# A change to a kernel

A Trainium2 kernel in raw Bass. Each change is traced through the code before it is run; then its result is given, and at the end why.

## The inputs

From the reference program:

~~~python
D_MODEL = 1024
BATCH = 1
SEQ = 256
DEPTH = 2
N_A = DEPTH // 2
N_B = DEPTH - N_A
N_META = 16
A_EXPAND = 128
A_HEADS = D_MODEL // A_EXPAND
A_DV = D_MODEL // A_HEADS
A_CHUNK = 64
B_HEADS = 16
B_HDIM = D_MODEL // B_HEADS
Q_BLOCK = 128
FG_BIAS_INIT = 2.0
D_FF = ((8 * D_MODEL // 3 + 63) // 64) * 64
CONV_W = 3
EPS = 1e-6
N_MIXERS = 2
N_GDN_LAYERS = (DEPTH + N_MIXERS - 1) // N_MIXERS
N_MLA_LAYERS = DEPTH // N_MIXERS
GDN_HEADS = 8
GDN_HEAD_DIM = 128
GDN_KEY_DIM = GDN_HEADS * GDN_HEAD_DIM
GDN_VALUE_DIM = GDN_HEADS * GDN_HEAD_DIM
GDN_CONV = 4
GDN_CHUNK = 64
GDN_IN = 2 * GDN_KEY_DIM + 2 * GDN_VALUE_DIM + 2 * GDN_HEADS
MLA_HEADS = 8
MLA_NOPE = 128
MLA_ROPE = 64
MLA_V = 128
MLA_Q_RANK = 384
MLA_KV_RANK = 256
MLA_IN = MLA_Q_RANK + MLA_KV_RANK + MLA_ROPE
ROPE_THETA = 10000.0
D_FF_2 = ((8 * D_MODEL + 3 * 256 - 1) // (3 * 256)) * 256
N_MOD = 6
_drawn_inputs = setup_inputs
def setup_inputs(seed=0):
    out = dict(first_inputs(seed))
    for name, value in second_inputs(seed + 1).items():
        if name != "x":
            out[name + "_2"] = value
    return out
def setup_inputs(seed=0):
    import zlib
    import numpy as np
    out = dict(_drawn_inputs(seed))
    spreads = {}
    factors = {'ada_b_2': 4.253,
     'norm_mix_g_2': 7.288,
     'norm_ffn_g_2': 5.751,
     'gdn_norm_g_2': 8.0,
     'mla_q_norm_g_2': 8.0,
     'mla_kv_norm_g_2': 8.0,
     'mla_w_uq_2': 2.704}
    for name, (base, spread) in spreads.items():
        noise = np.random.default_rng([zlib.crc32(name.encode()), seed]).standard_normal(out[name].shape)
        drawn = base * np.exp(spread * noise) if base else spread * noise
        out[name] = __import__('jax').numpy.asarray(drawn.astype(out[name].dtype))
    for name, factor in factors.items():
        out[name] = (out[name] * factor).astype(out[name].dtype)
    return out
~~~

## The kernel

This version passes the check below. Parts that the changes do not touch are left out, as marked.

~~~python
from contextlib import ExitStack
import concourse.bass as bass
from concourse import mybir
F32 = mybir.dt.float32
F32R = mybir.dt.float32r
ALU = mybir.AluOpType
ACT = mybir.ActivationFunctionType
AX = mybir.AxisListType
P = 128
D = 1024
KD = D // P
META = 16
SEQ = 256
T1 = META + SEQ
HEADS = 8
FOX_HEADS = 16
FF_TILES = 22
HALF_FF = FF_TILES // 2
CONV_LEAD = 2
EPS = 1e-6
NEG = -1e30
SLOTS = 4
LEAD = 3
# ... lines 24 to 43 left out
MOD_HOSTS, _at = {}, 0
for _name, _n, _every in (("a_in", 16, 2), ("a_out", 4, 1), ("down0", 16, 2), ("kv", 8, 1), ("b_q", 4, 1),
                          ("b_out", 4, 1), ("down1", 16, 2), ("gdn_gate", 4, 1)):
    MOD_HOSTS[_name] = (_at, _every)
# ... lines 48 to 50 left out
class Signal:
    def __init__(self, ctx, nc, name):
        self.sem = ctx.enter_context(nc.semaphore(name))
        self.base = 0
    def at(self, n):
        return self.base + n
    def passed(self, n):
        self.base += n
def fused_model(nc, w, params_d, consts_d, hT_d, c_d, pos_d, out_d):
    with ExitStack() as ctx:
        def sbuf(c, name, shape, dt=F32):
            return c.enter_context(nc.sbuf_tensor(name, shape, dt))
# ... lines 63 to 75 left out
        bank = [ctx.enter_context(nc.psum_tensor(f"bank{i}", [P, 512], F32)) for i in range(8)]
        sigs = {}
        def sig(name):
            if name not in sigs:
                sigs[name] = Signal(ctx, nc, name)
            return sigs[name]
# ... lines 82 to 88 left out
        ident, ones = con("ident"), con("ones")
        raw_loaded = [ctx.enter_context(nc.semaphore(f"raw_loaded{s}")) for s in range(SLOTS)]
        hi_split = sig("hi_split")
        lo_split = sig("lo_split")
        item_done = sig("item_done")
        item_out = sig("item_out")
        starts, at = {}, 0
        for name, n, blocks in STREAM:
# ... lines 97 to 99 left out
        mod_turns = [0, 0]
# ... lines 101 to 104 left out
        def each(eng, lo, hi, body, head=2):
# ... lines 106 to 109 left out
            turns = (hi - i) // SLOTS
# ... lines 111 to 118 left out
        def load(sp, name, r, s):
            first, n, blocks = starts[name]
            if not isinstance(r, int) or r >= SLOTS:
                sp.wait_ge(lo_split.sem, r - (SLOTS - 1))
            sp.dma_start(raw[:, s, 0:blocks * P], w[name][r - first, :, :]).then_inc(raw_loaded[s], 16)
# ... lines 124 to 127 left out
        def mod_load(sp, room, a, s):
            sp.dma_start(room[:, s, :, :], mod_w[a, :, :].rearrange("p (t k) -> p t k", t=2)).then_inc(mod_loaded[s], 16)
        def mod_column(dve, room, a, s, turn):
            dve.wait_ge(mod_loaded[s], (turn + 1) * 16)
            for t in range(2):
                last = dve.tensor_tensor_reduce(out=room[:, s, t, :], in0=room[:, s, t, :], in1=c_row[:, :], scale=1.0,
# ... lines 134 to 138 left out
            d = modf[:, at:at + 2] if isinstance(at, int) else modf[:, bass.ds(at, 2)]
            dve.tensor_tensor(d, mod_sum[:, s, :], par("ada_b", at, 2), ALU.add)
        def split_hi(act, r, s, turn, blocks):
            act.wait_ge(raw_loaded[s], (turn + 1) * 16)
            if not isinstance(r, int) or r >= SLOTS:
                act.wait_ge(item_done.sem, r - (SLOTS - 1))
            act.activation(w_hi[:, s, 0:blocks * P], raw[:, s, 0:blocks * P], ACT.Copy).then_inc(hi_split.sem, 1)
        def split_lo(dve, r, s, turn, blocks):
            dve.wait_ge(hi_split.sem, r + 1)
            dve.tensor_tensor(w_lo[:, s, 0:blocks * P], raw[:, s, 0:blocks * P],
                              w_hi[:, s, 0:blocks * P].bitcast(F32), ALU.subtract).then_inc(lo_split.sem, 1)
        def split_ahead(eng, split, r, s, turn, last, blocks):
            if not isinstance(r, int):
                split(eng, r + LEAD, (s + LEAD) % SLOTS, turn + (s + LEAD) // SLOTS, blocks)
            elif r + LEAD < ring_end:
                split(eng, r + LEAD, (s + LEAD) % SLOTS, turn + (s + LEAD) // SLOTS, item_of(r + LEAD)[3])
        def steps(eng, name, step, head=2):
            first, n, blocks = starts[name]
            cut = max(first, first + n - LEAD)
# ... lines 158 to 188 stand in the diff
                        elif r + ahead < ring_end:
                            load(sp, item_of(r + ahead)[0], r + ahead, (s + ahead) % SLOTS)
                        local = (s - first) % SLOTS
                        if hosts and local % every == 0:
                            a, slot, _ = mod_at(s, turn)
# ... lines 194 to 199 stand in the diff
                        for r in range(SLOTS, ahead):
                            load(sp, name, r, r % SLOTS)
                    cut = max(first, first + n - ahead)
# ... lines 203 to 210 stand in the diff
                            split_ahead(act, split_hi, r, s, turn, first + n, blocks)
                        if act_out:
                            act_out(act, r - first, (s - first) % SLOTS, lambda t: where(r, s, t))
                        if not early:
                            split_ahead(act, split_hi, r, s, turn, first + n, blocks)
                        if act_late:
                            act_late(act, r - first, (s - first) % SLOTS, lambda t: where(r, s, t))
                    if entry:
                        entry.act(act)
# ... lines 220 to 227 stand in the diff
                            split_ahead(dve, split_lo, r, s, turn, first + n, blocks)
                        local = (s - first) % SLOTS
                        if hosts and local % every == 0:
                            mod_column(dve, room, *mod_at(s, turn))
                        if dve_out:
                            dve_out(dve, r - first, (s - first) % SLOTS, lambda t: where(r, s, t))
                        if not early:
                            split_ahead(dve, split_lo, r, s, turn, first + n, blocks)
                        if dve_late:
                            dve_late(dve, r - first, (s - first) % SLOTS, lambda t: where(r, s, t))
# ... lines 238 to 258 stand in the diff
                        for t in range(tiles):
                            o = where(r, s, t)[:, 0:width]
                            for k in range(k_tiles):
                                b = slice((t * k_tiles + k) * P, (t * k_tiles + k + 1) * P)
                                xk = k0 + k
                                begin = xk == 0
# ... lines 265 to 270 stand in the diff
                                                 stop=end)
                        last.then_inc(item_done.sem, 1)
                        local = (s - first) % SLOTS
                        j = r - first
                        if sums and halves and local % 2 == 0 and (not isinstance(r, int) or j >= 2):
                            at = turn * (SLOTS // 2) + (s - first - 2) // 2
                            add_up(at, (local // 2 + 1) % 2)
                        if sums and not halves and j >= 1:
                            for t in range(tiles):
# ... lines 280 to 286 stand in the diff
                    each(pe, first, first + n, step, head)
# ... lines 288 to 302 stand in the diff
            def out(act, j, s, where):
                if halves and s % 2 == 0:
                    return
                item_ready(act, name, j)
                far = not isinstance(j, int) or j >= 4 or (not halves and j >= 2)
                if far:
                    back = (j - 1) // 2 - 1 if halves else (j - 1) * tiles
                    act.wait_ge(branch_summed.sem, branch_summed.at(back))
                for t in range(tiles):
                    at = (j - 1) // 2 if halves else j * tiles + t
                    d = work[:, at, cols[0]:cols[1]] if isinstance(at, int) else work[:, bass.ds(at, 1), cols[0]:cols[1]]
                    act.activation(d, where(t)[:, 0:width], ACT.Copy)
                    slot = s // 2 if halves else j % 2 * 2 + t
                    last = act.activation(squares[:, slot, 0:width], where(t)[:, 0:width], ACT.Square)
# ... lines 317 to 323 stand in the diff
        def copy_out(name, tiles, dst, tile0, width, func=ACT.Copy, scale=1.0):
            def out(act, j, s, where):
                item_ready(act, name, j)
                for t in range(tiles):
                    at = j * tiles + (tile0 + t)
                    d = dst[:, at, 0:width] if isinstance(at, int) else dst[:, bass.ds(at, 1), 0:width]
                    last = act.activation(d, where(t)[:, 0:width], func, scale=scale)
                last.then_inc(item_out.sem, 1)
            return out
        class NormEntry:
            def __init__(self, src, n, cols, gain, x_hi, x_lo, shift=None, residual=None, stats=True, count=D,
                         act_first=None, dve_first=None, act_then=None, dve_then=None):
                names = ("std_made", "rstd_made", "weighed", "h_added", "squared", "summed", "x_made", "x_high",
                         "x_split")
                std_made, rstd_made, weighed, h_added, squared, summed, x_made, x_high, x_split = map(sig, names)
                c0, c1 = cols
# ... lines 340 to 348 left out
                def act(act):
                    if normed:
                        act.activation(std[:, c0:c1], bank[7][:, 0:c1 - c0], ACT.Sqrt, scale=1.0 / D,
                                       bias=eps_col[:, 0:1]).then_inc(std_made.sem, 1)
                    if stats:
# ... lines 354 to 360 left out
                        act.activation(std[:, c0:c1], bank[6][:, 0:c1 - c0], ACT.Sqrt, scale=1.0 / count,
# ... lines 362 to 430 left out
            def passed(self):
                for s_, n_ in self.counts:
                    s_.passed(n_)
        class HeadNormEntry:
            def __init__(self, o, n, width, gain, gate, x_hi, x_lo, head_sq):
# ... lines 436 to 440 left out
                def act(act):
                    def high_part(k):
                        act.wait_ge(normed.sem, normed.at(k + 1))
                        act.activation(x_hi[:, k, 0:width], work[:, k, 0:width], ACT.Copy).then_inc(high.sem, 1)
# ... lines 445 to 457 left out
                def pool(pool):
                    for k in range(n):
                        pool.tensor_tensor(work[:, k, 0:width], o[:, k, :], gate(k), ALU.mult).then_inc(gated.sem, 1)
# ... lines 461 to 482 left out
            def passed(self):
                for s_, n_ in self.counts:
                    s_.passed(n_)
# ... lines 486 to 488 left out
        with nc.Block() as block:
            @block.sync
            def _(sp):
                sp.dma_start(h[:, :, :], hT_d).then_inc(h_in.sem, 16)
                sp.dma_start(params[:, :], params_d).then_inc(params_in.sem, 16)
                sp.dma_start(consts[:, :], consts_d).then_inc(consts_in.sem, 16)
                for r in range(LEAD):
                    load(sp, "a_in", r, r % SLOTS)
                sp.dma_start(c_row[:, :], c_d).then_inc(c_in.sem, 16)
                load(sp, "a_in", LEAD, LEAD)
            @block.vector
            def _(dve):
                dve.memset(eps_col[:, :], EPS)
            @block.scalar
            def _(act):
                act.wait_ge(h_in.sem, 16)
            @block.tensor
            def _(pe):
                pe.wait_ge(consts_in.sem, 16)
# ... lines 508 to 510 left out
                def _(dve):
                    for layer in range(2):
                        for part, gains in ((1, "norm_mix"), (4, "norm_ffn")):
                            dve.scalar_tensor_tensor(mod[:, layer, part, :], mod[:, layer, part, :], 1.0,
                                                     par(gains, layer * KD, KD), ALU.add, ALU.mult)
        gain1 = lambda layer, i: (lambda k: par("gains", (4 * layer + i) * KD + k))
        def up_product(layer, x_hi, x_lo, a_hi, a_lo, cols, up, conv, phase, entry):
            lead = 0 if cols[0] == 0 else CONV_LEAD * conv
            width_in = cols[1] - cols[0]
            width = width_in - lead
# ... lines 521 to 523 left out
            tapped, conved, silued, multiplied, high, halved = (sig("tapped"), sig("conved"), sig("silued"),
                                                                sig("multiplied"), sig("a_high"), sig("a_split"))
            first, n, _ = starts[up]
            taps = 4 if conv else 0
            def act_out(act, j, s, where):
                item_ready(act, up, j)
                if not conv:
                    return
                if not isinstance(j, int) or j >= 2:
                    act.wait_ge(multiplied.sem, multiplied.at(j - 1))
                for t, dst in ((0, gate), (1, value)):
                    act.activation(dst[:, s % 2, :], where(t)[:, lead:width_in], ACT.Copy,
                                   scale=par("conv", j + ((layer * 3 + 2) * 2 + t) * FF_TILES)).then_inc(tapped.sem, 1)
            def dve_out(dve, j, s, where):
                if not conv:
                    return
                for tap in (1, 0):
                    back = 2 - tap
                    skip = max(0, back - lead)
                    for t, dst in ((0, gate), (1, value)):
                        if tap == 1:
                            dve.wait_ge(tapped.sem, tapped.at(j * 2 + (t + 1)))
                        else:
                            dve.wait_ge(conved.sem, conved.at(j * 4 + (t + 1)))
                        d = dst[:, s % 2, skip:width]
                        last = dve.scalar_tensor_tensor(
                            d, where(t)[:, lead + skip - back:width_in - back],
                            par("conv", j + ((layer * 3 + tap) * 2 + t) * FF_TILES), d, ALU.mult, ALU.add)
                        last.then_inc(conved.sem, 1)
            def act_late(act, j, s, where):
                if conv:
                    act.wait_ge(conved.sem, conved.at(j * 4 + 3))
                if not isinstance(j, int) or j >= 2:
                    act.wait_ge(multiplied.sem, multiplied.at(j - 1))
                src = gate[:, s % 2, :] if conv else where(0)[:, 0:width]
                act.activation(act_s[:, s % 2, :], src, ACT.Silu).then_inc(silued.sem, 1)
            def dve_late(dve, j, s, where):
                dve.wait_ge(silued.sem, silued.at(j + 1))
                if conv:
                    dve.wait_ge(conved.sem, conved.at(j * 4 + 4))
                if not isinstance(j, int) or j >= 2:
                    dve.wait_ge(halved.sem, halved.at(j - 1))
                src = value[:, s % 2, :] if conv else where(1)[:, 0:width]
                dve.tensor_tensor(prod[:, s % 2, :], act_s[:, s % 2, :], src, ALU.mult).then_inc(multiplied.sem, 1)
            def pool_out(pool, j, s):
                pool.wait_ge(multiplied.sem, multiplied.at(j + 1))
                hi = a_hi[:, j, :] if isinstance(j, int) else a_hi[:, bass.ds(j, 1), :]
                lo = a_lo[:, j, :] if isinstance(j, int) else a_lo[:, bass.ds(j, 1), :]
                pool.tensor_copy(hi, prod[:, s % 2, :]).then_inc(high.sem, 1)
                pool.wait_ge(high.sem, high.at(j + 1))
                pool.tensor_tensor(lo, prod[:, s % 2, :], hi.bitcast(F32), ALU.subtract).then_inc(halved.sem, 1)
            prod = sbuf(phase, f"prod_{up}", [P, 2, width])
            if conv:
                def dve_conv(dve, j, s, where):
# ... lines 578 to 605 stand in the diff
                x_hi, x_lo = sbuf(phase, "x_hi_a", [P, KD, T1], F32R), sbuf(phase, "x_lo_a", [P, KD, T1], F32R)
                def first_high(act):
                    split_hi(act, 0, 0, 0, starts["a_in"][2])
                def high_then(act):
                    for r in range(1, LEAD):
                        split_hi(act, r, r, 0, starts["a_in"][2])
                    act.wait_ge(c_in.sem, 16)
                    act.activation(c_row[:, :], c_row[:, :], ACT.Silu).then_inc(c_ready.sem, 1)
                def first_low(dve):
                    dve.wait_ge(params_in.sem, 16)
                    split_lo(dve, 0, 0, 0, starts["a_in"][2])
                def low_then(dve):
                    for r in range(1, LEAD):
# ... lines 619 to 622 left out
                def a_in_out(act, j, s, where):
                    item_ready(act, "a_in", j)
                    for t in range(2):
                        at = j * 2 + t
                        d = qfig[:, at, :] if isinstance(at, int) else qfig[:, bass.ds(at, 1), :]
                        last = act.activation(d, where(t)[:, 0:T1], ACT.Copy)
                    last.then_inc(item_out.sem, 1)
                product("a_in", 2, KD, x_hi, x_lo, (0, T1), act_out=a_in_out, entry=entry)
            q, f, v, g = (qfig[:, i * KD:(i + 1) * KD, :] for i in range(4))
            hgrn2(nc, sbuf, sig, bank, q, f, v, g, work, par, con, ident)
            with ExitStack() as phase:
                x_hi, x_lo = sbuf(phase, "x_hi_b", [P, KD, T1], F32R), sbuf(phase, "x_lo_b", [P, KD, T1], F32R)
                entry = HeadNormEntry(v, HEADS, T1, lambda k: par("head_norm", k), lambda k: g[:, k, :], x_hi, x_lo, q)
                product("a_out", 2, KD, x_hi, x_lo, (0, T1), entry=entry, sums=(0, T1), sqrt_next=True)
        def ffn_layer(layer, cols, gain, up, down, residual, conv, shift=None):
            width = cols[1] - cols[0] - (CONV_LEAD if conv and cols[0] else 0)
            out = (cols[1] - width, cols[1])
            with ExitStack() as phase:
                a_hi = sbuf(phase, f"a_hi_{up}", [P, FF_TILES, width], F32R)
                a_lo = sbuf(phase, f"a_lo_{up}", [P, FF_TILES, width], F32R)
                with ExitStack() as inner:
                    x_hi = sbuf(inner, f"x_hi_{up}", [P, KD, T1], F32R)
# ... lines 645 to 652 stand in the diff
        with ExitStack() as outer:
            kv = sbuf(outer, "kv", [P, 2 * KD, T1])
            qf = sbuf(outer, "q_fox", [P, KD, T1])
            zf = sbuf(outer, "zf", [P, T1])
            with ExitStack() as phase:
                x_hi, x_lo = sbuf(phase, "x_hi_c", [P, KD, T1], F32R), sbuf(phase, "x_lo_c", [P, KD, T1], F32R)
                entry = NormEntry(lambda k: h[:, k, :], KD, (0, T1), lambda k: par("kv_norm", k), x_hi, x_lo,
                                  residual=(gain1(0, 3), True))
                product("kv", 2, KD, x_hi, x_lo, (0, T1), act_out=copy_out("kv", 2, kv, 0, T1), entry=entry)
                def fg_out(act, j, s, where):
                    item_ready(act, "fg", j)
                    act.activation(zf[0:FOX_HEADS, :], where(0)[0:FOX_HEADS, 0:T1], ACT.Identity,
                                   bias=par("fg_b", p1=FOX_HEADS)).then_inc(item_out.sem, 1)
                product("fg", 1, KD, x_hi, x_lo, (0, T1), act_out=fg_out)
                entry = NormEntry(lambda k: h[:, k, :], KD, (0, T1), gain1(1, 0), x_hi, x_lo, stats=False)
                product("b_q", 2, KD, x_hi, x_lo, (0, T1), act_out=copy_out("b_q", 2, qf, 0, T1, scale=0.125), entry=entry)
            with ExitStack() as phase:
                v_tok = sbuf(phase, "v_tok", [P, 3, D])
# ... lines 671 to 683 left out
            with ExitStack() as phase:
                x_hi, x_lo = sbuf(phase, "x_hi_d", [P, KD, T1], F32R), sbuf(phase, "x_lo_d", [P, KD, T1], F32R)
                entry = NormEntry(lambda k: qf[:, k, late[0]:late[1]], KD, late, None, x_hi, x_lo, stats=False)
                product("b_out", 2, KD, x_hi, x_lo, late, entry=entry, sums=late, sqrt_next=True)
# ... lines 688 to 690 left out
        with ExitStack() as outer:
            qkvg = sbuf(outer, "qkvg", [P, 4 * HEADS, SEQ])
            ab = sbuf(outer, "ab", [P, SEQ])
            with ExitStack() as phase:
# ... lines 695 to 699 left out
                def ab_out(act, j, s, where):
                    item_ready(act, "gdn_ab", j)
                    act.activation(ab[:, :], where(0)[:, 0:SEQ], ACT.Copy).then_inc(item_out.sem, 1)
# ... lines 703 to 713 left out
        with ExitStack() as outer:
# ... lines 715 to 719 left out
            with ExitStack() as phase:
# ... lines 721 to 723 left out
                product("mla_in", 2, KD, x_hi, x_lo, real, act_out=copy_out("mla_in", 2, latent, 0, SEQ), entry=entry,
                        sqrt_next=True)
# ... lines 726 to 729 left out
                entry = NormEntry(lambda k: latent[:, 3 + k, :], 2, whole, lambda k: par("kv_norm2", k), x_hi, x_lo,
                                  count=2 * P)
# ... lines 732 to 752 left out
        entry = NormEntry(lambda k: h[:, k, META:T1], KD, real, lambda k: par("final", k), None, None,
                          residual=(modcol(1, 5), False))
        stored = sig("stored")
        with nc.Block() as block:
            @block.scalar
            def _(act):
                entry.act(act)
            @block.vector
            def _(dve):
                entry.dve(dve)
            @block.tensor
            def _(pe):
                entry.pe(pe)
            @block.sync
            def _(sp):
                for k in range(KD):
                    sp.wait_ge(entry.made.sem, entry.made.at(k + 1))
                    sp.dma_start(out_d[:, k, :], work[:, k, META:T1]).then_inc(stored.sem, 16)
                sp.wait_ge(stored.sem, KD * 16)
def hgrn2(nc, sbuf, sig, bank, q, f, v, g, k, par, con, ident):
    real = (META, T1)
    tiles = [(0, META), (META, P), (META + P, P)]
    n_chunks = SEQ // 64
    with ExitStack() as scope:
# ... lines 777 to 781 left out
        sigmoided, silued = sig("f_sigmoided"), sig("g_silued")
# ... lines 783 to 796 left out
        with nc.Block() as block:
            @block.scalar
            def _(act):
# ... lines 800 to 818 left out
                for i in range(HEADS + behind + 2):
# ... lines 820 to 829 left out
                    if i >= HEADS + 2:
                        pair = slice((i - HEADS - 2) * 2, (i - HEADS - 1) * 2)
                        act.activation(g[:, pair, :], g[:, pair, :], ACT.Silu).then_inc(silued.sem, 1)
# ... lines 833 to 959 left out
            def _(act):
                act.activation(t[:, 0, :], z, ACT.Abs).then_inc(a_step.sem, 1)
                act.wait_ge(a_step.sem, a_step.at(1))
                act.activation(t[:, 0, :], t[:, 0, :], ACT.Exp, scale=-1.0).then_inc(a_step.sem, 1)
                act.wait_ge(a_step.sem, a_step.at(2))
                act.activation(t[:, 0, :], t[:, 0, :], ACT.Ln, bias=1.0).then_inc(a_step.sem, 1)
            @block.vector
            def _(dve):
                dve.wait_ge(a_step.sem, a_step.at(3))
                dve.scalar_tensor_tensor(t[:, 1, :], z, 0.0, t[:, 0, :], ALU.min, ALU.subtract).then_inc(c_step.sem, 1)
                dve.wait_ge(c_step.sem, c_step.at(1))
                dve.tensor_tensor_scan(t[:, 2, :], con("ones_row", p1=n), t[:, 1, :], 0.0, ALU.mult,
                                       ALU.add).then_inc(c_step.sem, 1)
                dve.wait_ge(c_step.sem, c_step.at(2))
                dve.tensor_scalar(neg_c[:, :], t[:, 2, :], -1.0, None, ALU.mult)
                dve.wait_ge(c_turned.sem, c_turned.at(1))
                dve.tensor_copy(c_tok[0:META, 0, :], bank[0][0:META, 0:n])
                dve.tensor_copy(c_tok[:, 1:3, :], bank[0][:, n:3 * n].rearrange("p (x c) -> p x c", x=2))
            @block.tensor
            def _(pe):
                pe.wait_ge(c_step.sem, c_step.at(2))
                for x, (t0, m) in enumerate(((0, META), (META, P), (META + P, P))):
                    last = pe.transpose(bank[0][0:m, x * n:(x + 1) * n], t[:, 2, t0:t0 + m], ident[0:n, 0:n])
                last.then_inc(c_turned.sem, 1)
# ... lines 984 to 990 left out
        def _(pe):
            for t in range(n_tiles):
                if t >= 4:
                    pe.wait_ge(copied.sem, copied.at(t - 3))
                for x, (t0, n) in enumerate(chunks):
                    last = pe.transpose(bank[t % 4][0:n, x * P:(x + 1) * P], src(t)[:, t0:t0 + n], ident)
                last.then_inc(turned.sem, 1)
        @block.scalar
        def _(act):
            for t in range(n_tiles):
                act.wait_ge(turned.sem, turned.at(t + 1))
                x = 0
                if chunks[0][1] < P:
                    n = chunks[0][1]
                    act.activation(dst[0:n, 0, t * P:(t + 1) * P], bank[t % 4][0:n, 0:P], ACT.Copy)
                    x = 1
                act.activation(dst[:, x:len(chunks), t * P:(t + 1) * P],
                               bank[t % 4][:, x * P:len(chunks) * P].rearrange("p (x c) -> p x c", c=P),
                               ACT.Copy).then_inc(copied.sem, 1)
    turned.passed(n_tiles)
    copied.passed(n_tiles)
def attention(nc, sbuf, sig, bank, name, n_heads, dv, chunks, logits, v_tok, out, con, ident, row_add=None):
    width = chunks[-1][0] + chunks[-1][1]
    nt = len(chunks)
    offs = [sum(q0 + qn for q0, qn in chunks[:x]) for x in range(nt)]
    cols = offs[-1] + width
    full = [y for y in range(nt) if chunks[y][1] == P]
    per = P // dv
    pt_off, at = {}, 0
# ... lines 1020 to 1029 left out
    with ExitStack() as scope:
# ... lines 1031 to 1041 left out
        with nc.Block() as block:
# ... lines 1043 to 1106 left out
            def _(act):
                for i in range(n_heads + 3):
# ... lines 1109 to 1126 left out
                    if i >= 3 and (i - 3) % per == per - 1:
                        t = (i - 3) // per
                        act.wait_ge(pv_done.sem, pv_done.at(i - 2))
                        act.activation(out[:, t, 0:width], bank[6 + t % 2][:, 0:width], ACT.Copy).then_inc(pv_out.sem, 1)
# ... lines 1131 to 1134 left out
def gdn_in_product(sig, starts, product, item_ready, item_out, x_hi, x_lo, real, qkvg, u, par, entry):
    tapped, conved, silued = sig("tapped"), sig("conved"), sig("silued")
    n = starts["gdn_qkv"][1]
    def act_out(act, j, s, where):
        item_ready(act, "gdn_qkv", j)
        if not isinstance(j, int) or j >= 2:
            act.wait_ge(silued.sem, silued.at(j * 2 - 2))
        for t in range(2):
            act.activation(u[:, 2 * (s % 2) + t, :], where(t)[:, 0:SEQ], ACT.Copy,
                           scale=par("gdn_conv", j * 8 + (t * 4 + 3))).then_inc(tapped.sem, 1)
    def dve_out(dve, j, s, where):
        for tap in (2, 1, 0):
            back = 3 - tap
            for t in range(2):
                if tap == 2:
                    dve.wait_ge(tapped.sem, tapped.at(j * 2 + (t + 1)))
                else:
                    dve.wait_ge(conved.sem, conved.at(j * 6 + (2 * (1 - tap) + t + 1)))
                d = u[:, 2 * (s % 2) + t, back:SEQ]
                dve.scalar_tensor_tensor(d, where(t)[:, 0:SEQ - back], par("gdn_conv", j * 8 + (t * 4 + tap)), d,
                                         ALU.mult, ALU.add).then_inc(conved.sem, 1)
        dve.wait_ge(conved.sem, conved.at(j * 6 + 6))
        dve.sem_inc(item_out.sem, 1)
    def act_late(act, j, s, where):
        for t in range(2):
            act.wait_ge(conved.sem, conved.at(j * 6 + (5 + t)))
            at = j * 2 + t
            d = qkvg[:, at, :] if isinstance(at, int) else qkvg[:, bass.ds(at, 1), :]
            act.activation(d, u[:, 2 * (s % 2) + t, :], ACT.Silu).then_inc(silued.sem, 1)
    product("gdn_qkv", 2, KD, x_hi, x_lo, real, act_out=act_out, dve_out=dve_out, act_late=act_late, entry=entry,
            signals=(("tapped", 2 * n), ("conved", 6 * n), ("silued", 2 * n)))
    def gate_out(act, j, s, where):
# ... lines 1167 to 1171 left out
        last.then_inc(item_out.sem, 1)
    product("gdn_gate", 2, KD, x_hi, x_lo, real, act_out=gate_out)
def delta_rule(nc, sbuf, sig, bank, qkvg, ab, work, par, con, ident, ones, eps_col):
    H, C = HEADS, P
    q, k, v = qkvg[:, 0:H, :], qkvg[:, H:2 * H, :], qkvg[:, 2 * H:3 * H, :]
    with ExitStack() as scope:
        rows = sbuf(scope, "gate_rows", [P, SEQ])
        tok = sbuf(scope, "gate_tok", [P, 2, P])
        both = sbuf(scope, "coupling_inverse", [P, 2, 2 * H, C])
# ... lines 1181 to 1184 left out
        with ExitStack() as inner:
            t = sbuf(inner, "gate_room", [H, 6, SEQ])
            neg_a = sbuf(inner, "neg_a", [H, 1])
            sq = both[:, :, :, :].rearrange("p a (h x) c -> p a h (x c)", x=2)
# ... lines 1189 to 1191 left out
            with nc.Block() as block:
                @block.gpsimd
                def _(pool):
                    pool.memset(rows[:, :], 0.0).then_inc(z_step.sem, 1)
                @block.scalar
                def _(act):
                    for a, x in enumerate((q, k)):
                        act.activation(sq[:, a, :, :], x, ACT.Square).then_inc(squared.sem, 1)
# ... lines 1200 to 1209 left out
                    for h in range(H):
                        act.wait_ge(summed.sem, summed.at(h + 1))
                        o = bank[h][:, 0:2 * SEQ].rearrange("p (a t) -> p a t", a=2)
                        act.activation(sq[:, :, h, :], o, ACT.Ln, bias=eps_col[:, 0:1]).then_inc(logged.sem, 1)
                    for h in range(H):
                        act.wait_ge(logged.sem, logged.at(h + 1))
                        act.activation(sq[:, :, h, :], sq[:, :, h, :], ACT.Exp, scale=-0.5).then_inc(ready.sem, 1)
# ... lines 1217 to 1249 left out
                def _(pe):
                    pe.wait_ge(squared.sem, squared.at(2))
                    for h in range(H):
                        for a in range(2):
                            last = pe.matmul(bank[h][:, a * SEQ:(a + 1) * SEQ], ones, sq[:, a, h, :], start=True,
                                             stop=True)
                        last.then_inc(summed.sem, 1)
                    pe.wait_ge(logged.sem, logged.at(H))
                    pe.wait_ge(rows_ready.sem, rows_ready.at(1))
                    for x in range(2):
                        last = pe.transpose(bank[6][:, x * P:(x + 1) * P], rows[:, x * C:(x + 1) * C], ident)
                    last.then_inc(rows_turned.sem, 1)
# ... lines 1262 to 1359 left out
                def _(pool):
                    for l in range(levels):
                        for g in range(groups):
                            if l == 1:
                                pool.wait_ge(updated.sem, updated.at(g + 1))
                            elif l:
                                pool.wait_ge(lo_t.sem, lo_t.at((l - 2) * groups + g + 1))
                            u = slice(4 * g, 4 * g + 4)
                            pool.tensor_tensor(Lo[:, u, :], LT[:, u, :],
                                               con("levels", l * P, P).unsqueeze(1).broadcast_to([P, 4, P]),
                                               ALU.mult).then_inc(masked.sem, 1)
# ... lines 1371 to 1475 left out
                def _(act):
                    for i in range(H + 3):
                        if i < H:
                            act.wait_ge(r1.sem, r1.at(i + 1))
                            act.activation(vn0[:, i, :], bank[i % 2][:, 0:P], ACT.Copy).then_inc(r1_out.sem, 1)
                            act.activation(wT[:, i, :], bank[i % 2][:, P:2 * P], ACT.Copy,
                                           scale=-1.0).then_inc(r1_out.sem, 1)
                        if 1 <= i <= H:
                            act.wait_ge(r2.sem, r2.at(i))
                            act.activation(S1[:, i - 1, :], bank[2 + (i - 1) % 2][:, 0:P],
                                           ACT.Copy).then_inc(r2_out.sem, 1)
                @block.vector
                def _(dve):
                    for i in range(2, H + 3):
                        if i <= H + 1:
                            h = i - 2
                            dve.wait_ge(r3.sem, r3.at(h + 1))
                            dve.tensor_copy(vn1[:, h, :], bank[4 + h % 2][:, 0:P]).then_inc(r3_out.sem, 1)
                        if i >= 3:
                            h = i - 3
                            dve.wait_ge(r4.sem, r4.at(h + 1))
                            dve.tensor_copy(q[:, h, :], bank[6 + h % 2][:, 0:2 * C]).then_inc(r4_out.sem, 1)
            for s, n in ((r1, H), (r1_out, 2 * H), (r2, H), (r2_out, H), (r3, H), (r3_out, H), (r4, H), (r4_out, H)):
                s.passed(n)
def rope_angles(nc, sbuf, sig, sin_cos, pos_d, con):
# ... lines 1501 to 1506 left out
    with ExitStack() as scope:
        pos = sbuf(scope, "positions", [P, SEQ], mybir.dt.int32)
        a = sbuf(scope, "angles", [P, 4, SEQ])
        with nc.Block() as block:
            @block.sync
            def _(sp):
                sp.dma_start(pos[:, :], pos_d).then_inc(pos_in.sem, 16)
            @block.vector
            def _(dve):
                count = [0]
                def then(ins):
                    count[0] += 1
                    ins.then_inc(step.sem, 1)
                    dve.wait_ge(step.sem, step.at(count[0]))
                dve.wait_ge(pos_in.sem, pos_in.at(16))
                ang, turns, s, c = (a[:, i, :] for i in range(4))
# ... lines 1523 to 1534 left out
            def _(act):
                act.wait_ge(step.sem, step.at(11))
                act.activation(sin_cos[:, 0, :], a[:, 2, :], ACT.Sin)
                act.activation(sin_cos[:, 1, :], a[:, 3, :], ACT.Sin)
        pos_in.passed(16)
        step.passed(11)
def rotate(nc, sbuf, sig, bank, parts, sin_cos, con):
    rotated, sined, cosined, summed = sig("rotated"), sig("sined"), sig("cosined"), sig("rope_summed")
    tiles = [(part, t) for part, n in parts for t in range(n)]
# ... lines 1544 to 1547 left out
            def _(pe):
                for i, (x, t) in enumerate(tiles):
                    pe.matmul(bank[i][:, 0:SEQ], con("rotate"), x[:, t, :], start=True, stop=True).then_inc(rotated.sem, 1)
            @block.vector
            def _(dve):
                for i, (x, t) in enumerate(tiles):
                    dve.wait_ge(rotated.sem, rotated.at(i + 1))
                    dve.tensor_tensor(other[:, i, :], bank[i][:, 0:SEQ], sin_cos[:, 0, :], ALU.mult).then_inc(sined.sem, 1)
                    dve.tensor_tensor(x[:, t, :], x[:, t, :], sin_cos[:, 1, :], ALU.mult).then_inc(cosined.sem, 1)
                    dve.wait_ge(sined.sem, sined.at(i + 1))
                    dve.wait_ge(cosined.sem, cosined.at(i + 1))
                    dve.tensor_tensor(x[:, t, :], x[:, t, :], other[:, i, :], ALU.add).then_inc(summed.sem, 1)
# ... lines 1560 to 1581 left out
    both = np.stack([fa.reshape(D, FF_TILES, P), fb.reshape(D, FF_TILES, P)], axis=2)
# ... lines 1583 to 1617 left out
    def put(name, v, at=0):
# ... lines 1619 to 1684 left out
~~~

## The check

Each version is built for the chip and then run in the instruction-level simulator with its race detector on. The run must end, and the outputs must be finite and agree with the reference within bounds. A version can fail by a data race, a semaphore race, a deadlock, NaN or inf, wrong values, a read of memory that it has not written, or a refusal by the build. The simulator fills memory that was never written with NaN and refuses most reads of bytes that still belong to an earlier tile. The race detector takes semaphore waits and drains, with what follows from them, as order. Queue order serves between TensorE's matmuls and transposes, except in the row-tile case below; on another engine it does not order a compute instruction's write after an earlier compute instruction's read, whatever the distance. It also counts as data races, when nothing orders them, two engines on one PSUM bank and 32-partition quadrant, reads included; two matmuls from different row tiles of one tiling mode into one bank and quadrant; and two Pool instructions in which different Q7 cores both read or both write the same 16 partitions, the cores being counted from each operand's start partition. A wait on an engine's compute instruction covers its earlier compute instructions. Most reads of SBUF or PSUM bytes last written under another tensor's name are refused, padding included.

## Change 1, to the kernel above

~~~diff
--- before.py
+++ after.py
@@ -158,31 +158,31 @@
             each(eng, first, cut, step, head)
             for r in range(cut, first + n):
                 step(r, r % SLOTS, r // SLOTS)
-        def product(name, tiles, k_tiles, x_hi, x_lo, cols, act_out=None, dve_out=None, pool_out=None, halves=False,
-                    signals=(), dve_late=None, act_late=None, entry=None, sums=None, sqrt_next=False):
-            first, n, blocks = starts[name]
-            width = cols[1] - cols[0]
-            def where(r, s, t):
-                if halves:
-                    return bank[((s - first) % SLOTS) // 2]
-                return bank[4 * (s % 2) + t]
-            mod_first, every = MOD_HOSTS.get(name, (0, 0))
-            hosts = n // every if every else 0
-            ahead = LEAD + SLOTS
-            with ExitStack() as inner, nc.Block() as block:
-                if hosts:
-                    room = sbuf(inner, f"mod_w_{name}", [P, 2, 2, D])
+        class Product:
+            def __init__(self, name, tiles, k_tiles, x_hi, x_lo, cols, act_out=None, dve_out=None, pool_out=None,
+                         halves=False, signals=(), dve_late=None, act_late=None, entry=None, sums=None,
+                         sqrt_next=False, room=None, room_free=None, squares=None, x_ready=None):
+                first, n, blocks = starts[name]
+                width = cols[1] - cols[0]
+                def where(r, s, t):
+                    if halves:
+                        return bank[((s - first) % SLOTS) // 2]
+                    return bank[4 * (s % 2) + t]
+                mod_first, every = MOD_HOSTS.get(name, (0, 0))
+                hosts = n // every if every else 0
+                ahead = LEAD + SLOTS
+                turns0 = list(mod_turns)
+                for i in range(2):
+                    mod_turns[i] += (hosts + 1 - i) // 2
                 if sums:
-                    act_out = branch_out(name, tiles, sums, sbuf(inner, f"branch_sq_{name}", [P, 4, T1]), halves)
-                    sq = act_out.squares
+                    act_out = branch_out(name, tiles, sums, squares, halves)
                 head = 4 if sums else 2
                 def mod_at(s, turn):
                     slot = (s - first) % SLOTS // every % 2
                     i = turn * (SLOTS // every) + (s - first) // every
                     turns = turn * (SLOTS // every // 2) + (s - first - every * slot) // (2 * every)
-                    return i + mod_first, slot, turns + mod_turns[slot]
-                @block.sync
-                def _(sp):
+                    return i + mod_first, slot, turns + turns0[slot]
+                def sync(sp):
                     def step(r, s, turn):
                         if not isinstance(r, int):
                             load(sp, name, r + ahead, (s + ahead) % SLOTS)
@@ -194,6 +194,8 @@
                             if not isinstance(a, int) or a + 2 < mod_first + hosts:
                                 sp.wait_ge(mod_used.sem, a + 1)
                                 mod_load(sp, room, a + 2, slot)
+                    if hosts and room_free:
+                        sp.wait_ge(item_done.sem, room_free)
                     for i in range(min(2, hosts)):
                         mod_load(sp, room, mod_first + i, i)
                     if first == 0:
@@ -203,8 +205,7 @@
                     each(sp, first, cut, step)
                     for r in range(cut, first + n):
                         step(r, r % SLOTS, r // SLOTS)
-                @block.scalar
-                def _(act):
+                def scalar(act):
                     def step(r, s, turn):
                         early = not act_late or isinstance(r, int) and r == first + n - 1
                         if early:
@@ -220,8 +221,7 @@
                     if sqrt_next:
                         act.activation(std[:, 0:1], eps_col[:, 0:1], ACT.Sqrt)
                     steps(act, name, step, head)
-                @block.vector
-                def _(dve):
+                def vector(dve):
                     def step(r, s, turn):
                         early = not act_late or isinstance(r, int) and r == first + n - 1
                         if early:
@@ -238,21 +238,21 @@
                     if entry:
                         entry.dve(dve)
                     steps(dve, name, step)
-                @block.gpsimd
-                def _(pool):
+                def gpsimd(pool):
                     if entry and entry.pool:
                         entry.pool(pool)
                     if pool_out:
                         each(pool, first, first + n,
                              lambda r, s, turn: pool_out(pool, r - first, (s - first) % SLOTS))
-                @block.tensor
-                def _(pe):
+                def tensor(pe):
                     def step(r, s, turn):
                         i = r
                         pe.wait_ge(lo_split.sem, i + 1)
                         if not halves:
                             if not isinstance(i, int) or i >= 2:
                                 pe.wait_ge(item_out.sem, i - 1)
+                        elif isinstance(i, int) and i == first:
+                            pe.wait_ge(item_out.sem, i - 1)
                         elif (s - first) % 2 == 0:
                             pe.wait_ge(item_out.sem, i - 2)
                         k0 = HALF_FF * ((s - first) % 2) if halves else 0
@@ -265,6 +265,8 @@
                                 end = xk == (FF_TILES if halves else k_tiles) - 1
                                 if entry and isinstance(r, int) and r == first and t == 0:
                                     pe.wait_ge(entry.split.sem, entry.split.at(k + 1))
+                                if x_ready and isinstance(r, int) and r <= first + 1:
+                                    pe.wait_ge(x_ready.sem, x_ready.at(xk + 1))
                                 pe.matmul(o, w_hi[:, s, b], x_hi[:, xk, cols[0]:cols[1]], start=begin, stop=False)
                                 pe.matmul(o, w_hi[:, s, b], x_lo[:, xk, cols[0]:cols[1]], start=False, stop=False)
                                 last = pe.matmul(o, w_lo[:, s, b], x_hi[:, xk, cols[0]:cols[1]], start=False,
@@ -280,7 +282,8 @@
                                 add_up((j - 1) * tiles + t, (j - 1) % 2 * 2 + t)
                     def add_up(t, slot):
                         pe.wait_ge(branch_squared.sem, branch_squared.at(t + 1))
-                        pe.matmul(bank[7][:, 0:width], ones, sq[:, slot, 0:width], start=isinstance(t, int) and t == 0,
+                        pe.matmul(bank[7][:, 0:width], ones, squares[:, slot, 0:width],
+                                  start=isinstance(t, int) and t == 0,
                                   stop=isinstance(t, int) and t == KD - 1).then_inc(branch_summed.sem, 1)
                     if entry:
                         entry.pe(pe)
@@ -288,15 +291,46 @@
                     if sums:
                         for t in range(KD - (1 if halves else tiles), KD):
                             add_up(t, 1 if halves else (n - 1) % 2 * 2 + t % 2)
-            for i in range(2):
-                mod_turns[i] += (hosts + 1 - i) // 2
-            if sums:
-                branch_squared.passed(KD)
-                branch_summed.passed(KD)
-            if entry:
-                entry.passed()
-            for name_, count in signals:
-                sig(name_).passed(count)
+                def passed():
+                    if sums:
+                        branch_squared.passed(KD)
+                        branch_summed.passed(KD)
+                    if entry:
+                        entry.passed()
+                    for name_, count in signals:
+                        sig(name_).passed(count)
+                self.sync, self.scalar, self.vector, self.gpsimd, self.tensor = sync, scalar, vector, gpsimd, tensor
+                self.passed = passed
+        def mod_room(scope, name):
+            return sbuf(scope, f"mod_w_{name}", [P, 2, 2, D]) if name in MOD_HOSTS else None
+        def run(*products):
+            with nc.Block() as block:
+                @block.sync
+                def _(sp):
+                    for p in products:
+                        p.sync(sp)
+                @block.scalar
+                def _(act):
+                    for p in products:
+                        p.scalar(act)
+                @block.vector
+                def _(dve):
+                    for p in products:
+                        p.vector(dve)
+                @block.gpsimd
+                def _(pool):
+                    for p in products:
+                        p.gpsimd(pool)
+                @block.tensor
+                def _(pe):
+                    for p in products:
+                        p.tensor(pe)
+            for p in products:
+                p.passed()
+        def product(name, *args, sums=None, **kwargs):
+            with ExitStack() as inner:
+                squares = sbuf(inner, f"branch_sq_{name}", [P, 4, T1]) if sums else None
+                run(Product(name, *args, sums=sums, room=mod_room(inner, name), squares=squares, **kwargs))
         branch_squared, branch_summed = sig("branch_squared"), sig("branch_summed")
         def branch_out(name, tiles, cols, squares, halves):
             width = cols[1] - cols[0]
@@ -317,7 +351,6 @@
                     last.then_inc(branch_squared.sem, 1)
                 act.wait_ge(branch_squared.sem, branch_squared.at((j + 1) // 2 if halves else (j + 1) * tiles))
                 act.sem_inc(item_out.sem, 2 if halves else 1)
-            out.squares = squares
             return out
         def item_ready(eng, name, j):
             eng.wait_ge(item_done.sem, j + (starts[name][0] + 1))
@@ -578,28 +611,31 @@
                     dve_out(dve, j, s, where)
                     dve.wait_ge(conved.sem, conved.at(j * 4 + 4))
                     dve.sem_inc(item_out.sem, 1)
-                product(up, 2, KD, x_hi, x_lo, cols, act_out=act_out, dve_out=dve_conv, pool_out=pool_out,
-                        act_late=act_late, dve_late=dve_late, entry=entry,
-                        signals=(("tapped", 2 * n), ("conved", 4 * n), ("silued", n), ("multiplied", n),
-                                 ("a_high", n), ("a_split", n)))
+                return Product(up, 2, KD, x_hi, x_lo, cols, act_out=act_out, dve_out=dve_conv, pool_out=pool_out,
+                               act_late=act_late, dve_late=dve_late, entry=entry,
+                               signals=(("tapped", 2 * n), ("conved", 4 * n), ("silued", n), ("multiplied", n),
+                                        ("a_high", n), ("a_split", n)))
             else:
                 def dve_plain(dve, j, s, where):
                     dve_late(dve, j, s, where)
                     dve.wait_ge(multiplied.sem, multiplied.at(j + 1))
                     dve.sem_inc(item_out.sem, 1)
-                product(up, 2, KD, x_hi, x_lo, cols, act_out=lambda a, j, s, wh: (act_out(a, j, s, wh),
-                                                                                act_late(a, j, s, wh)),
-                        dve_out=dve_plain, pool_out=pool_out, entry=entry,
-                        signals=(("silued", n), ("multiplied", n), ("a_high", n), ("a_split", n)))
-        def down_product(down, a_hi, a_lo, out, sums):
+                return Product(up, 2, KD, x_hi, x_lo, cols,
+                               act_out=lambda a, j, s, wh: (act_out(a, j, s, wh), act_late(a, j, s, wh)),
+                               dve_out=dve_plain, pool_out=pool_out, entry=entry,
+                               signals=(("silued", n), ("multiplied", n), ("a_high", n), ("a_split", n)))
+        def down_product(down, a_hi, a_lo, out, sums, scope):
             def act_out(act, j, s, where):
                 if s % 2 == 1:
                     item_ready(act, down, j)
                     at = (j - 1) // 2
                     d = work[:, at, out[0]:out[1]] if isinstance(at, int) else work[:, bass.ds(at, 1), out[0]:out[1]]
                     act.activation(d, where(0)[:, 0:out[1] - out[0]], ACT.Copy).then_inc(item_out.sem, 2)
-            product(down, 1, HALF_FF, a_hi, a_lo, (0, out[1] - out[0]), act_out=None if sums else act_out, halves=True,
-                    sums=sums and out, sqrt_next=True)
+            room = mod_room(scope, down)
+            squares = sbuf(scope, f"branch_sq_{down}", [P, 4, T1]) if sums else None
+            return Product(down, 1, HALF_FF, a_hi, a_lo, (0, out[1] - out[0]), act_out=None if sums else act_out,
+                           halves=True, sums=sums and out, sqrt_next=True, squares=squares,
+                           room=room, room_free=starts[down][0], x_ready=sig("a_split"))
         with ExitStack() as outer:
             qfig = sbuf(outer, "qfig", [P, 4 * KD, T1])
             with ExitStack() as phase:
@@ -645,8 +681,9 @@
                     x_lo = sbuf(inner, f"x_lo_{up}", [P, KD, T1], F32R)
                     entry = NormEntry(lambda k: h[:, k, cols[0]:cols[1]], KD, cols, gain, x_hi, x_lo, shift=shift,
                                       residual=residual)
-                    up_product(layer, x_hi, x_lo, a_hi, a_lo, cols, up, conv, inner, entry)
-                down_product(down, a_hi, a_lo, out, sums=bool(conv))
+                    first_part = up_product(layer, x_hi, x_lo, a_hi, a_lo, cols, up, conv, inner, entry)
+                with ExitStack() as inner:
+                    run(first_part, down_product(down, a_hi, a_lo, out, bool(conv), inner))
         ffn_layer(0, (0, T1), gain1(0, 2), "up0", "down0", (gain1(0, 1), True), 1)
         late = (META - CONV_LEAD, T1)
         real = (META, T1)
~~~

### Trace

1. The diff, in order.
   - `product` becomes class `Product`. The `mod_turns` snapshot moves to construction, and `squares`, `room`, `room_free` and `x_ready` become arguments.
   - `sync` adds `sp.wait_ge(item_done.sem, room_free)` before the first `mod_load`.
   - `tensor` adds `elif isinstance(i, int) and i == first: pe.wait_ge(item_out.sem, i - 1)` for halves, and `x_ready` waits for r <= first + 1.
   - `add_up` reads `squares` by argument.
   - `run` puts several products in one Block, with `passed()` after it.
   - `up_product` and `down_product` return objects. `ffn_layer` closes the up scope, opens a scope for down's room and squares, and runs both in one Block. The barrier between up and down disappears.

2. Signal bases. `x_ready.at(xk + 1)` is evaluated while `tensor` emits, before any `passed()`, so its base is the one used by up's `halved.at`. Down item 0 has k0 = 0 and waits 1..11; item 1 has k0 = 11 and waits 12..22. Up has 22 tiles, so the last target equals the total count. Every a_hi/a_lo tile is ready before its first read, since `halved` follows both Pool writes. Later items follow in the PE queue.

3. Room over dead tensors. x_hi and x_lo take 8*272*4 = 8704 bytes each, 17408 together. If placed at the same start, room takes 4*1024*4 = 16384 bytes. Can its DMA land before PE finishes reading x? With F = starts[down][0], item index F-1 raises item_done to F, and SP waits for F. The entry's writes to x were waited on by PE through `entry.split`. The overlap is ordered.

4. Squares take 4352 bytes and may reach the conv buffers after x_lo. ACT's first write to them follows `item_ready` for j = 1, so item F+1 is done. That needed a_split 22, which follows the last multiplied, silued and conved signals. The old readers are finished, so this closes.

5. SP progress. Up's last step loads F+6 and waits lo_split >= F+3, given by DVE splitting F+2 in its final up step, placed early. After that SP waits item_done >= F, which needs no later load. No cycle appears.

6. `sqrt_next` writes `std[:, 0:1]` on ACT without a barrier. In the conv case ACT has already waited for the last item's conved value from DVE, after the entry's work on DVE. An earlier DVE read of std is covered.

7. PSUM banks at the seam. Up uses `bank[4 * (s % 2) + t]`: banks 0,1 for even r and 4,5 for odd r. Down uses `bank[((s - first) % SLOTS) // 2]`: items F and F+1 use bank 0, F+2 and F+3 use bank 1. The parity of F therefore matters. The STREAM table is left out, but counts can be formed from the printed products and MOD_HOSTS: a_in 16, a_out 4, up0 22, down0 16.
   - Layer 0: up0 starts at 20 and F = 42. Item 41 is in banks 4,5 and item 40 in 0,1. Item 42 waits item_out >= 41, so items 0..40 are out. Bank 0 is free. Item 44 waits item_out >= 42 before bank 1, also fine.

8. Layer 1: after down0 the index is 58. kv has 8 items, giving 66. fg has one tile of 16 heads, and `fg_out` writes a single zf, so one item: 67. b_q 4 gives 71 and b_out 4 gives 75. up1 covers 75..96, so F = 97. Its middle item, 86, is in banks 0,1 as any even item is. Its last item, 96, has s = 0 and `where` gives banks 0 and 1. Item 95 is in banks 4 and 5.

9. Does the new wait protect bank 0 here? Item 97 has local 0, bank 0, and the new branch waits `item_out >= 96`. Each earlier item adds one (halves add two per pair), so 96 means items 0..95 are out. Item 96's own release would make it 97. Nothing in this wait covers item 96.

10. Other waits before item 97's first matmul: lo_split >= 98 is the split of item 97, done by DVE in up's step 94 through LEAD = 3. `x_ready.at(1)` concerns activation tile 0, released long ago. Later k waits reach only a_split 11 in item 97, while item 96 is j = 21. No wait covers its readers.
    The readers of item 96 are ACT `activation(dst..., where(t)[:, lead:width_in])` with t = 0 on bank 0, and DVE's taps on `where(0)`, both issued after item_done 97. PE issues item 97 behind item 96 and writes bank 0 with start=True over the same partitions. PE queue order fixes write against write only. The Trainium skill's PSUM page says a write by TensorE and an access by ScalarE or VectorE to one bank and quadrant at once is a collision, and that such accesses need a semaphore guard. Before the change the Block end gave that order. The suspicion holds: an unordered write against two engines' reads.

11. Does the same parity spare the products within a run? Inside up, item i waits item_out >= i-1 and uses the banks of item i-2, so the normal scheme is sound. Only the seam with odd F reuses the banks of item F-1.

12. A second matter: a plain (non-conv) up increments item_out on DVE after `multiplied.at(j + 1)`. Pool can reach a_split 22 from that multiplied, PE can finish F+1, and ACT can add 2 to item_out, all without DVE's final increment. PE's wait item_out >= F at item F+2 could then be met by either. lo_split F+3 precedes that increment and does not order it. The calls to those layers are left out, but they come later in the kernel.

13. Weighing. The scope reuse, counts and SP progress close. The layer 1 seam leaves PE's write to bank 0 unordered with ACT and DVE reading item 96, on every schedule by dependence, and it comes before the plain-layer semaphore question. Overwritten values would also follow, but the race detector should object first. The remaining doubt is the unseen STREAM table, on which the odd F rests. The forecast is a data race on PSUM bank 0.

Verdict before the run: it fails with a data race (chance of passing: 6 in 100).

### Result

The version failed with a data race.

~~~text
PsumBankConflict: PSUM bank conflict (core 0): Activation READ(bank0) and the earlier PE WRITE(bank0) both use PSUM bank 0, partitions 0-31, and nothing orders them: the earlier instruction is PE instruction #4888 and engine Activation is only synchronized with PE instructions through #4883.
Prior Instruction I-8298 :  PE Matmult out=[dt.float32@bank0_set:[[512, 128], [1, 256]]] in=[dt.float32r@a_lo_up1_set+256:[[5632, 128], [1, 256]], dt.float32r@w_hi_set+2176:[[8192, 128], [1, 128]]] start_tensor_calc=False stop_tensor_calc=False tile_size=(128, 128) tile_position=(0, 0) 
Current Instruction I-6967 : ACT Activation wait:S[multiplied]>=42 out=[dt.float32@gate_up1_set+256:[[512, 128], [1, 256]]] in=[dt.float32@bank0_set+2:[[512, 128], [1, 256]], 0, dt.float32@feature_params_set+337:[[601, 128], [1, 1]], 0] func=ActivationFunctionType.Copy  update:S[tapped]++1
~~~

## Trying a fix

Steps 8 to 10 found it. The PE matmul reads `a_lo_up1` tile 1 and `w_hi` slot 1 (item 97); ACT's `multiplied` >= 42, base 22 plus 20, is item 96 reading bank 0. The seam wait needs one more `item_out` count, item 96's own.

~~~diff
--- before.py
+++ after.py
@@ -253,5 +253,5 @@
                                 pe.wait_ge(item_out.sem, i - 1)
                         elif isinstance(i, int) and i == first:
-                            pe.wait_ge(item_out.sem, i - 1)
+                            pe.wait_ge(item_out.sem, i)
                         elif (s - first) % 2 == 0:
                             pe.wait_ge(item_out.sem, i - 2)
~~~

At the seam PE now waits for `item_out` >= 97. `dve_conv` gives that count after `conved` covers the ACT copies and all taps of item 96. The release needs only items PE has already issued, so no cycle forms. The same wait orders a plain up's last DVE increment before ACT's later +2, which closes step 12. The remaining risk is a hidden fault in the later layers or in reused room. Chance of passing: 88 in 100.

The patched version passed the check.

The run confirms that the new count orders item 96's readers before item 97. The patched version was not run on a chip. It cures the fault and keeps one Block. The first down item can no longer overlap the last up item's release. Where `first` is even, as in layer 0, that order is more than bank 0 needs, though with a plain up it also closes step 12.

## Why change 1 failed

The deciding rule is in the Trainium skill's PSUM page and in the check: two engines on one bank and quadrant need an ordering, and PE queue order gives none against ACT or DVE. Up and down previously ran in separate Blocks, whose boundary supplied it. A chip is open to harm too, through collision errors and through matmuls overwriting item 96 before its taps are read.

The trace in hindsight. The forecast was right. Steps 8 to 10 decided it, and they hold. Step 8 rested on the left-out `STREAM` table, and the message bears its parity out.

Step 12's second fault, for a non-conv up, is not shown by either run, and the calls to those layers are left out. By the printed code, PE's wait for `item_out` F at item F+2 could be met by ACT's +2 without DVE's last +1. The patched version lacks it, since item F itself waits for `item_out` >= F before ACT can add its 2.

To carry over. When two products with different PSUM bank formulas are merged into one Block, compute the banks of the last items and of the next product's first items for the start index of each call. Where they share a bank, some wait must order the earlier item's readers before the write, such as one that counts that item's release.
